# A change to a kernel

A Trainium2 kernel in raw Bass. Each change is traced through the code before it is run; then its result is given, and at the end why.

## The inputs

From the reference program:

~~~python
D_MODEL = 1024
BATCH = 1
SEQ = 512
DEPTH = 1
CHUNK = 64
Q_BLOCK = 128
POOL_WIDTH = D_MODEL // 2
POOL_WINDOWS = (2, 4, 8, 16)
N_POOL_GROUPS = len(POOL_WINDOWS)
POOL_GROUP = POOL_WIDTH // N_POOL_GROUPS
SB_HEAD_DIM = 64
SB_HEADS = (D_MODEL // 2) // SB_HEAD_DIM
SB_WIDTH = SB_HEADS * SB_HEAD_DIM
IN_WIDTH = POOL_WIDTH + 3 * SB_WIDTH
N_BRANCHES = 2
D_FF = 4 * D_MODEL
RMS_EPS = 1e-6
DEPTH_2 = 2
N_META = 16
N_A_LAYERS = DEPTH_2 // 2
N_B_LAYERS = DEPTH_2 - N_A_LAYERS
NORM_EPS = 1e-6
GDN_QK_HEADS = 8
GDN_V_HEADS = 16
GDN_DK = 128
GDN_DV = 128
GDN_CONV = 4
GDN_CHUNK = 64
GDN_QK_W = GDN_QK_HEADS * GDN_DK
GDN_V_W = GDN_V_HEADS * GDN_DV
GDN_CONV_W = 2 * GDN_QK_W + GDN_V_W
GDN_IN_W = GDN_CONV_W + GDN_V_W + 2 * GDN_V_HEADS
MLA_HEADS = 16
MLA_NOPE = 128
MLA_ROPE = 64
MLA_V = 128
MLA_Q_RANK = 256
MLA_KV_RANK = 128
MLA_QK = MLA_NOPE + MLA_ROPE
MLA_V_W = MLA_HEADS * MLA_V
MLA_IN_W = MLA_Q_RANK + MLA_V_W
ROPE_THETA = 10000.0
def setup_inputs(seed=0):
    out = dict(first_inputs(seed))
    for name, value in second_inputs(seed + 1).items():
        if name != "x":
            out[name + "_2"] = value
    return out
def setup_inputs(seed=0):
    import zlib
    import numpy as np
    out = dict(_drawn_inputs(seed))
    spreads = {}
    factors = {'pool_scale': 3.732,
     'b_gate': 8.0,
     'g_post_mix': 3.021,
     'g_pre_mlp': 3.278,
     'g_post_mlp': 3.426,
     'pre_norm_2': 2.696,
     'post_norm_2': 3.822,
     'gdn_out_norm_2': 5.064,
     'kv_norm_2': 5.725,
     'kv_latent_norm_2': 5.904,
     'mla_q_latent_norm_2': 8.0}
    for name, (base, spread) in spreads.items():
        noise = np.random.default_rng([zlib.crc32(name.encode()), seed]).standard_normal(out[name].shape)
        drawn = base * np.exp(spread * noise) if base else spread * noise
        out[name] = __import__('jax').numpy.asarray(drawn.astype(out[name].dtype))
    for name, factor in factors.items():
        out[name] = (out[name] * factor).astype(out[name].dtype)
    return out
~~~

## The kernel

This version passes the check below. Parts that the changes do not touch are left out, as marked.

~~~python
import concourse.bass as bass
import numpy as np
from concourse import mybir
from contextlib import ExitStack
F32 = mybir.dt.float32
FR = mybir.dt.float32r
BF16 = mybir.dt.bfloat16
ALU = mybir.AluOpType
ACT = mybir.ActivationFunctionType
AX = mybir.AxisListType
P = 128
D = 1024
KT = D // P
SEQ, META = 512, 16
T = META + SEQ
HALF = T // 2
PW = KT * P
RING = 4
AHEAD = 2
NG = 4
HG = 4
QUERY_TILES = (0, 2, 1, 3)
CHUNKS = 5
# ... lines 24 to 31 left out
P_GDN = P_FF + 64
P_KV = P_GDN + 64
P_MLA = P_KV + 5
# ... lines 35 to 57 left out
def two(ap):
    return ap.rearrange("p (a b) -> p a b", a=2)
def build(nc, A, out):
    ctx = ExitStack()
    with ctx:
        def sb(name, cols, dt=F32):
            return ctx.enter_context(nc.sbuf_tensor(name, [P, cols], dt))
# ... lines 65 to 68 left out
        X = sb("x_res", KT * T)[:].rearrange("p (k t) -> p k t", k=KT)
        x_home = nc.dram_tensor("x_home", (P, KT, T), F32).ap()
        mats = sb("mats", NMAT * P)[:].rearrange("p (m n) -> p m n", m=NMAT)
        cols = sb("cols", NCOL)
        conv_w = sb("conv_w", NG * 32)
        rows_ab = sb("rows_ab", 32)
        rope = sb("rope", 2 * T)[:].rearrange("p (a t) -> p a t", a=2)
        small = sb("small", 768)
        with nc.sbuf_tensor("wp_s", [P, 1024], FR) as wpt:
            wp_s = wpt[:].rearrange("p (h n) -> p h n", h=2)
        qs_f = sb("qs_f", 1024)
        with nc.sbuf_tensor("wba_s", [P, 2 * 256 + 96], FR) as wba_all:
            pass
        wba_f = sb("wba_f", 2 * 256 + 96)
        wba_s = wba_all[:, 0:512].rearrange("p (h k n) -> p h k n", h=2, k=KT)
# ... lines 84 to 91 stand in the diff
        F = sb("work", 9408)
        with nc.sbuf_tensor("y_split", [P, 2 * KT * T], FR) as yt:
            Y = yt[:].rearrange("p (h k t) -> p h k t", h=2, k=KT)
        OV = sb("ov", 2 * KT * T)
        with nc.sbuf_tensor("aux", [P, 3200], FR) as AUX:
            pass
        AX2 = sb("aux_f", 3200)
        wp_raw = small[:, 0:512]
        wba_raw = small[:, 512:768]
        krope = small[:, 0:T]
        PS = ctx.enter_context(nc.psum_tensor("ps", [P, 8, 512], F32))
        def acc2(b):
            return PS[:, b:b + 2, 0:HALF]
        def norm_scratch(t, base, n):
            v = [t[:, base + i * T:base + i * T + n] for i in range(6)]
            return dict(sq=v[0:2], sum=v[2], rs=v[3], tmp=v[4:6])
# ... lines 108 to 113 stand in the diff
        vt = vtf.rearrange("p (s c) -> p s c", s=4)
        aprob = F[:, 2048 + 8 * SEQ:2048 + 8 * SEQ + 1280]
        ABS, SPF = (ab0, ab1), (sp0, sp1)
        ge = (F[:, 8192:8704], F[:, 8704:9216])
        gate_home = [gates[:, m, :] for m in range(4)]
        gate_home += [qs_f[:, 0:SEQ], qs_f[:, SEQ:2 * SEQ], F[:, 7424:7936], AX2[:, 2560:3072]]
# ... lines 120 to 124 left out
        pa, pb, pc = (F[:, 4096 + i * (PADC + SEQ):4096 + (i + 1) * (PADC + SEQ)] for i in range(3))
# ... lines 126 to 134 left out
        accT = F[:, 0:KT * T].rearrange("p (k t) -> p k t", k=KT)
# ... lines 136 to 143 left out
        TN = [quad(OV, 2560 + 512 * c) for c in range(CHUNKS)]
        AT = [quad(OV, 5120 + 512 * c) for c in range(CHUNKS)]
        U = [quad(AX2, 512 * c) for c in range(CHUNKS)]
        S = quad(OV, 7680)
        CL = (quad(F, 8448), quad(AX2, 2560))
        QS = (quad(qs_f, 0), quad(qs_f, 512))
        C0 = QS
        VB, KD, R, VN, QD, SQO, RO = (quad(OV, 512 * i) for i in range(7))
        SD = quad(OV, 4112)
        zrow = (small[:, 0:T], wba_f[:, 0:T], F[:, 8448:8448 + T], AX2[:, 2560:2560 + T])
        zsig = OV[:, 3584:3584 + T]
# ... lines 155 to 162 stand in the diff
        al_e = OV[:, 3440:3456]
        ba_f = OV[:, 3456:3456 + T]
        spare = mats.rearrange("p m n -> p (m n)")
        PR = (spare[:, 1792:1792 + 272], OV[:, 0:T])
        PT = (OV[:, 528:912].rearrange("p (c n) -> p c n", c=3),
              OV[:, 912:1552].rearrange("p (c n) -> p c n", c=CHUNKS))
        rq = (OV[:, 528:1040], OV[:, 1040:1552])
        VT = OV[:, 1552:4112].rearrange("p (c n) -> p c n", c=CHUNKS)
        YM = yt[:, 4112:8208].rearrange("p (h k t) -> p h k t", h=2, k=4)
        mz = (qs_f[:, 0:SEQ], qs_f[:, SEQ:2 * SEQ], spare[:, 1280:1792], spare[:, 128:640])
        mzsig = wba_f[:, 0:SEQ]
        FILL = (5, 1)
        TAIL = (4, 6, 5, 1)
        sems = {}
        def sem(name):
            if name not in sems:
                sems[name] = ctx.enter_context(nc.semaphore(name))
            return sems[name]
# ... lines 181 to 183 left out
        used = sem("panel_used")
        def mat(i, n=P):
            return mats[0:n, i, 0:n]
        def col(name, i=0, n=P):
            return cols[0:n, COL[name] + i:COL[name] + i + 1]
        def turn(p, i, length):
            return p if i is None else p + i * length
        def split_high(act, p, i=None, length=0):
            s = p % RING
            rounds = 16 * (p // RING + 1)
            act.wait_ge(landed[s], rounds if i is None else rounds + i * (16 * length // RING))
            if p >= RING:
                act.wait_ge(used, turn(p - RING + 1, i, length))
            act.activation(wsp[:, s, 0, :], raw[:, s, :], ACT.Copy).then_inc(hi_ready, 1)
        def split_low(pool, p, i=None, length=0):
            s = p % RING
            pool.wait_ge(hi_ready, turn(p + 1, i, length))
            pool.tensor_tensor(wsp[:, s, 1, :], raw[:, s, :], wsp[:, s, 0, :].bitcast(F32),
                               ALU.subtract).then_inc(lo_ready, 1)
# ... lines 203 to 206 left out
        def mm3t(pe, b, wh, wl, x, k, start, stop):
            for a in range(2):
                c = slice(a * HALF, (a + 1) * HALF)
                last = mm3(pe, PS[:, b + a, 0:HALF], wh, wl, x[:, 0, k, c], x[:, 1, k, c], start, stop)
            return last
        def panel(p, kt):
            s = p % RING
            c = slice(kt * P, (kt + 1) * P)
            return wsp[:, s, 0, c], wsp[:, s, 1, c]
        def tile_512(pe, p, b, x, i=None, length=0, x_ready=None, signal=True):
            pe.wait_ge(lo_ready, turn(p + 1, i, length))
            for kt in range(KT):
                if x_ready is not None:
                    pe.wait_ge(*split_ready(x_ready, kt + 1))
                last = mm3(pe, PS[:, b, :], *panel(p, kt), x[:, 0, kt, META:T], x[:, 1, kt, META:T],
                           kt == 0, kt == KT - 1)
            last.then_inc(used, 1)
# ... lines 224 to 230 left out
        NORMS = ["n1", "nA", "n2", "nB", "n3", "nC", "n4", "nD"]
        SPLITS = ["n1", "n2", "n3", "n4", "n5"]
        ADDS = ["nA", "nB", "nC", "nD"]
        ON_PE = ["n2", "n3", "n4"]
        ON_DVE = ["n1", "nA", "nB", "nC", "nD"]
        def nth(tag, k, per=KT, among=NORMS):
            return per * among.index(tag) + k
        def split_ready(tag, k):
            return sem("norm_lo"), nth(tag, k, among=SPLITS)
        def added(tag, k):
            return sem("norm_added_pool" if k % 2 else "norm_added"), nth(tag, k // 2 + 1, KT // 2, among=ADDS)
        def squares_read(tag, k):
            if tag in ON_PE:
                return sem("norm_acc"), nth(tag, k + 1, among=ON_PE)
            return sem("norm_sum"), nth(tag, max(1, k), KT - 1, among=ON_DVE)
        def norm_square(act, tag, src, N, kt, ready=None):
            if ready is not None:
                act.wait_ge(*ready(kt))
            if kt >= 2:
                act.wait_ge(*squares_read(tag, kt - 2))
            act.activation(N["sq"][kt % 2], src(kt), ACT.Square).then_inc(sem("norm_sq"), 1)
        def norm_squares(act, tag, src, N, ready=None):
            for kt in range(KT):
                norm_square(act, tag, src, N, kt, ready)
        def norm_sum_step(dve, tag, N, kt):
            dve.wait_ge(sem("norm_sq"), nth(tag, kt + 1))
            if kt > 1:
                dve.wait_ge(*squares_read(tag, kt - 1))
            dve.tensor_tensor(N["sum"], N["sq"][0] if kt == 1 else N["sum"], N["sq"][kt % 2],
                              ALU.add).then_inc(sem("norm_sum"), 1)
        def norm_sum(dve, tag, N):
            for kt in range(1, KT):
                norm_sum_step(dve, tag, N, kt)
        def norm_mean(pe, tag, N, wide, b=4, m=MEAN_D):
            if tag in ON_PE:
                for kt in range(KT):
                    pe.wait_ge(sem("norm_sq"), nth(tag, kt + 1))
                    for a in range(2 if wide else 1):
                        w = HALF if wide else SEQ
                        last = pe.matmul(PS[:, b + a, 0:w], mat(m), N["sq"][kt % 2][:, a * w:(a + 1) * w],
                                         start=kt == 0, stop=kt == KT - 1)
                    last.then_inc(sem("norm_acc"), 1)
                return
            pe.wait_ge(*squares_read(tag, KT - 1))
            if wide:
                pe.matmul(PS[:, b, 0:HALF], mat(m), N["sum"][:, 0:HALF], start=True, stop=True)
                last = pe.matmul(PS[:, b + 1, 0:HALF], mat(m), N["sum"][:, HALF:T], start=True, stop=True)
            else:
                last = pe.matmul(PS[:, b, :], mat(m), N["sum"], start=True, stop=True)
            last.then_inc(sem("norm_mean"), 1)
        def norm_rsqrt(act, tag, N, wide, b=4):
            if tag in ON_PE:
                act.wait_ge(*squares_read(tag, KT - 1))
            else:
                act.wait_ge(sem("norm_mean"), nth(tag, 1, 1, among=ON_DVE))
            src = acc2(b) if wide else PS[:, b, :]
            dst = two(N["rs"]) if wide else N["rs"]
            act.activation(dst, src, ACT.Ln, bias=col("eps")).then_inc(sem("norm_ln"), 1)
            act.wait_ge(sem("norm_ln"), nth(tag, 1, 1))
            act.activation(N["rs"], N["rs"], ACT.Exp, scale=-0.5).then_inc(sem("norm_rs"), 1)
        def norm_apply(dve, tag, src, gain, N, lo_at, need=None):
            dve.wait_ge(sem("norm_rs"), nth(need or tag, 1, 1))
            for kt in range(KT + 1):
                if kt < KT:
                    if kt >= 2:
                        dve.wait_ge(*split_ready(tag, kt - 1))
                    dve.scalar_tensor_tensor(out=N["tmp"][kt % 2], in0=src(kt), scalar=col(gain, kt),
                                             in1=N["rs"], op0=ALU.mult, op1=ALU.mult)\
                       .then_inc(sem("norm_scaled"), 1)
                if kt:
                    dve.wait_ge(sem("norm_hi"), nth(tag, kt, among=SPLITS))
                    dve.tensor_tensor(lo_at(1, kt - 1), N["tmp"][(kt - 1) % 2],
                                      lo_at(0, kt - 1).bitcast(F32), ALU.subtract)\
                       .then_inc(sem("norm_lo"), 1)
        def norm_high(act, tag, N, at):
            for kt in range(KT):
                act.wait_ge(sem("norm_scaled"), nth(tag, kt + 1, among=SPLITS))
                act.activation(at(0, kt), N["tmp"][kt % 2], ACT.Copy).then_inc(sem("norm_hi"), 1)
        def norm_add(dve, tag, src, gain, N, c):
            dve.wait_ge(sem("norm_rs"), nth(tag, 1, 1))
            for kt in range(KT):
                if kt >= 2:
                    dve.wait_ge(*added(tag, kt - 2))
                dve.scalar_tensor_tensor(out=N["tmp"][kt % 2], in0=src(kt), scalar=col(gain, kt),
                                         in1=N["rs"], op0=ALU.mult, op1=ALU.mult)\
                   .then_inc(sem("norm_branch"), 1)
                if kt % 2 == 0:
                    dve.wait_ge(sem("norm_branch"), nth(tag, kt + 1, among=ADDS))
# ... lines 319 to 324 stand in the diff
                pool.tensor_tensor(X[:, kt, c], X[:, kt, c], N["tmp"][1], ALU.add)\
                    .then_inc(sem("norm_added_pool"), 1)
        REAL, ALL = slice(META, T), slice(0, T)
        def hs(c):
            return lambda part, kt: HS[:, part, kt, c]
# ... lines 330 to 349 left out
        def sigmoid(act, count, buf, out_ap):
            act.wait_ge(sem("sig_min"), count)
            act.activation(buf, buf, ACT.Ln, bias=1.0).then_inc(sem("sig_ln"), 1)
            act.wait_ge(sem("sig_ln"), count)
            act.activation(out_ap, buf, ACT.Exp, scale=-1.0).then_inc(sem("sigmoid"), 1)
# ... lines 355 to 365 left out
        def _(sp):
            for q in range(4):
                sp.dma_start(X[:, 2 * q:2 * q + 2, META:T], A["x"][:, 2 * q:2 * q + 2, :]).then_inc(sem(f"x_in{q}"), 16)
# ... lines 369 to 374 left out
            sp.dma_start(X[:, :, 0:META], A["meta"]).then_inc(sem("late_in"), 16)
            sp.dma_start(conv_w[:, :], A["conv"]).then_inc(sem("late_in"), 16)
            sp.dma_start(rows_ab[:, :], A["rows"]).then_inc(sem("late_in"), 16)
            sp.dma_start(rope, A["rope"]).then_inc(sem("late_in"), 16)
# ... lines 379 to 392 left out
        def _(pool):
# ... lines 394 to 399 left out
            pool.memset(F[:, 0:KT * SEQ], 0.0).then_inc(sem("acc_zero"), 1)
# ... lines 401 to 404 left out
            pool.memset(F[:, 0:KT * T], 0.0).then_inc(sem("acc_zero"), 1)
            def gdn_group(g, first):
# ... lines 407 to 416 left out
                def first_level(c):
# ... lines 418 to 423 left out
                    pool.tensor_tensor(C0[k % 2][0:n, :, 0:n], M[c][0:n, :, 0:n],
                                       mats[0:n, LEVEL, 0:n].unsqueeze(1).to_broadcast([n, HG, n]),
                                       ALU.mult).then_inc(sem("g_c0"), 1)
# ... lines 427 to 444 left out
                for s, (l, c) in enumerate(STEPS):
                    n = tokens(c)[1]
                    if s == 0 and not first:
# ... lines 448 to 450 left out
                    pool.tensor_tensor(CL[s % 2][0:n, :, 0:n], M[c][0:n, :, 0:n],
                                       mats[0:n, LEVEL + l, 0:n].unsqueeze(1).to_broadcast([n, HG, n]),
                                       ALU.mult).then_inc(sem("g_cl"), 1)
                    if s in (5, 9):
                        low(10 + (s - 5) // 4)
                if not first:
                    for j in range(12, 16):
                        low(j)
# ... lines 459 to 465 stand in the diff
            def mla_group(g, first):
                for j in range(MLA_FIRST if first else 12):
                    p, i, length = mla_panel(j, g)
                    split_low(pool, p + AHEAD, i, length)
            mla_loop(pool, mla_group)
            for t in range(4):
                split_low(pool, PANELS - 4 + AHEAD + t)
            norm_add_odd(pool, "nD", N2r, REAL)
        @block.scalar
        def _(act):
            act.preload_act_table_set("natural_log_exp_and_others")
            norm_squares(act, "n1", lambda k: X[:, k, REAL], N1, ready=lambda k: (sem(f"x_in{k // 2}"), 16))
            act.wait_ge(sem("consts_in"), 32)
            act.activation(ones_r[:, 0, :], mats[:, NEG_TRI, :], ACT.Copy).then_inc(sem("const_act"), 1)
            act.activation(ones_r[:, 1, :], mats[:, NEG_ONES, :], ACT.Copy).then_inc(sem("const_act"), 1)
            act.activation(mats_b[:, 0, :], mats[:, IDENT, :], ACT.Copy).then_inc(sem("const_act"), 1)
            act.activation(mats_b[:, 1, :], mats[:, MASK_SB, :], ACT.Copy).then_inc(sem("const_act"), 1)
            act.activation(mats_b[:, 2, :], mats[:, MASK_MLA, :], ACT.Copy).then_inc(sem("const_act"), 1)
# ... lines 484 to 488 left out
            act.activation(wp_s[:, 0, :], wp_raw, ACT.Copy).then_inc(sem("wp_hi"), 1)
            act.activation(wba_s[:, 0, :, :], wba_raw.rearrange("p (k n) -> p k n", k=KT), ACT.Copy)\
               .then_inc(sem("wp_hi"), 1)
            act.activation(wba_all[:, 512:608], mats[:, ONES, 0:96], ACT.Copy).then_inc(sem("wp_hi"), 1)
            for g in range(2):
                split_high(act, P_U + g + AHEAD)
            def pool_front(g):
                act.wait_ge(used, P_U + g + 1)
                if g:
                    act.wait_ge(sem("pool_lo"), g)
                act.activation(pa[:, PADC:], PS[:, POOL_BANKS[g], :], ACT.Copy).then_inc(sem("proj_ev"), 1)
# ... lines 500 to 503 left out
                act.activation(pool_c[g % 2][0], pool_r[g % 2], ACT.Copy).then_inc(sem("pool_hi"), 1)
            def pool_back(g):
                act.wait_ge(sem("pool_scaled"), g + 1)
                act.activation(Y[:, 0, g, REAL], pool_r[g % 2], ACT.Copy).then_inc(sem("pool_y"), 1)
# ... lines 508 to 512 left out
            def pair(i, first=False):
                front = P_PAIR + 5 * i
                for j, dst in enumerate((qf, kf, vf)):
                    if j == 2 or not first:
                        split_high(act, front + AHEAD + j)
                    act.wait_ge(used, front + j + 1)
# ... lines 519 to 641 left out
            act.dma_start(x_home, X).then_inc(sem("x_moved"), 16)
            def gdn_group(g, first):
# ... lines 644 to 665 left out
                    act.activation(two(l2r[t % 2]), acc2(6), ACT.Ln, bias=col("eps")).then_inc(sem("l2_ln"), 1)
                    act.wait_ge(sem("l2_ln"), c)
                    act.activation(l2r[t % 2], l2r[t % 2], ACT.Exp, scale=-0.5).then_inc(sem("l2_rs"), 1)
                def decays(c):
# ... lines 670 to 673 left out
                    for h in range(HG):
                        act.activation(e[:, h, :], PS[0:n, DECAY_BANK[c], h * P:h * P + n], ACT.Abs,
                                       scale=-1.0, bias=smg[0:n, 2, c, h:h + 1]).then_inc(sem("g_eabs"), 1)
# ... lines 677 to 726 left out
                for s, (l, c) in enumerate(STEPS):
# ... lines 728 to 735 left out
                    act.activation(QS[s % 2][0:rows, :, start:n],
                                   PS[0:rows, s % 2, :].rearrange("p (h n) -> p h n", h=HG)[:, :, start:n],
                                   ACT.Copy).then_inc(sem("g_qs"), 1)
                    if s in (5, 9):
                        split_ahead(10 + (s - 5) // 4)
                def norm_o(c):
# ... lines 742 to 746 left out
                    act.activation(RO[:, :, 0:n], bank(2, n), ACT.Ln, bias=col("eps")).then_inc(sem("g_oln"), 1)
# ... lines 748 to 750 left out
                def exp_z(t):
                    act.wait_ge(sem("z_copy"), gst(g, 4, t + 1))
                    if t:
                        act.wait_ge(sem("z_silu"), gst(g, 4, t))
                    act.activation(zsig, zrow[t], ACT.Exp, scale=-1.0).then_inc(sem("sig_exp"), 1)
                def sigmoid_z(t):
                    sigmoid(act, nth_z(g, t), zsig, zsig)
                def high_y(t):
                    act.wait_ge(sem("z_y0"), gst(g, 4, t + 1))
                    act.wait_ge(sem("z_y"), gst(g, 4, t + 1))
                    act.activation(YX[:, 0, t, :], zrow[t], ACT.Copy).then_inc(sem("z_hi"), 1)
                for c in range(CHUNKS):
                    n = tokens(c)[1]
                    at = gst(g, CHUNKS, c + 1)
                    if c:
# ... lines 766 to 768 left out
                        act.activation(QD[:, :, 0:n], bank(2, n), ACT.Exp).then_inc(sem("g_eg"), 1)
# ... lines 770 to 773 left out
                    act.activation(VN[0:n, :, :], PS[0:n, 3, :].rearrange("p (h n) -> p h n", h=HG),
                                   ACT.Copy).then_inc(sem("g_vns"), 1)
# ... lines 776 to 780 left out
                    act.activation(SQO[:, :, 0:n], bank(4, n), ACT.Square).then_inc(sem("g_sqo"), 1)
                    if c < 4:
                        sigmoid_z(c)
                norm_o(CHUNKS - 1)
                if first:
                    act.wait_ge(sem("x_moved"), 16)
                else:
                    p, i, length = gdn_panel(15, g)
                    act.wait_ge(used, turn(p + 1, i, length))
# ... lines 790 to 828 stand in the diff
                def split_ahead(j):
                    if j < last_panel:
                        p, i, length = mla_panel(j, g)
                        split_high(act, p + AHEAD, i, length)
                def exp_z(t):
                    act.wait_ge(sem("z_copy"), gst(g, 4, 16 + t + 1))
                    if t:
                        act.wait_ge(sem("z_silu"), gst(g, 4, 16 + t))
                    act.activation(mzsig, mz[t], ACT.Exp, scale=-1.0).then_inc(sem("sig_exp"), 1)
                split_ahead(0)
                act.wait_ge(sem("m_kn"), gst(g, 1, 1))
                for h in range(HG):
                    act.activation(two(KN[:, h, :]), acc2(2 * h), ACT.Copy).then_inc(sem("kn_ev"), 1)
                split_ahead(1)
                act.wait_ge(sem("z_y"), gst(g, 4, 16))
                if not first:
                    for t in range(4):
                        act.activation(YM[:, 0, t, :], mz[t], ACT.Copy).then_inc(sem("z_hi"), 1)
                split_ahead(2)
                p, i, length = mla_panel(2, g)
                act.wait_ge(used, turn(p + 1, i, length))
# ... lines 850 to 888 left out
            for t in range(4):
                act.activation(YM[:, 0, t, :], mz[t], ACT.Copy).then_inc(sem("z_hi"), 1)
# ... lines 891 to 895 left out
        def _(dve):
# ... lines 897 to 921 left out
            def pool_front(g):
                steps = g * (g + 1) // 2
                dve.wait_ge(sem("proj_ev"), g + 1)
                src, w = pa, 1
                for k in range(g + 1):
                    dst = (pb, pc)[k % 2]
# ... lines 928 to 932 left out
                    src, w = dst, 2 * w
# ... lines 934 to 1034 left out
            dve.memset(tiny[:, 8:9], 0.0).then_inc(sem("g_add"), 8)
# ... lines 1036 to 1062 left out
            def gdn_group(g, first):
# ... lines 1064 to 1112 left out
                def attend(c):
                    n = tokens(c)[1]
                    k = ORDER.index(c)
                    src = PS[0:META, 4, 2 * P:4 * P].rearrange("p (h n) -> p h n", h=2)[:, :, 0:META] \
# ... lines 1117 to 1135 left out
                    dve.tensor_copy(two(zrow[t]), acc2(6 if t else 0)).then_inc(sem("z_copy"), 1)
# ... lines 1137 to 1211 left out
                    dve.wait_ge(sem("z_copy"), gst(g, 4, t + 1))
# ... lines 1213 to 1232 left out
                    dve.wait_ge(sem("g_add"), gst(g, 8, m + 1 - 8))
                    dve.tensor_tensor(two(accT[:, m, :]), two(accT[:, m, :]), acc2(6), ALU.add)\
                       .then_inc(sem("g_add"), 1)
                for c in range(CHUNKS):
# ... lines 1237 to 1261 left out
                    if c < LATER:
                        if c:
                            dve.wait_ge(sem("g_su"), later)
                        for q in range(2):
                            dve.tensor_tensor(KD[0:n, 2 * q:2 * q + 2, :],
                                              PS[0:n, 0, q * P:(q + 1) * P].unsqueeze(1).to_broadcast([n, 2, P]),
                                              smg[0:n, 4, c, 2 * q:2 * q + 2].unsqueeze(2).to_broadcast([n, 2, P]),
                                              ALU.mult).then_inc(sem("g_kd"), 1)
                    if c:
# ... lines 1271 to 1275 left out
                        dve.tensor_tensor(by_pair(QD[:, :, 0:n]), by_pair(QD[:, :, 0:n]),
                                          pairs(QKV[:, 2:4, o:o + n], P, n), ALU.mult).then_inc(sem("g_qd"), 1)
# ... lines 1278 to 1281 left out
                    if c < LATER:
                        dve.wait_ge(sem("g_su"), gst(g, LATER, c + 1))
                        if c:
                            dve.wait_ge(sem("g_s1"), gst(g, LATER - 1, c))
                            dve.tensor_tensor(S, SD, bank(5, P, P), ALU.add).then_inc(sem("g_s"), 1)
# ... lines 1287 to 1299 left out
                low_y(3)
            mla_loop(dve, gdn_group)
            for m in range(8):
                if m % 2 == 0:
                    dve.wait_ge(used, P_KV - 4 + m // 2 + 1)
# ... lines 1305 to 1333 stand in the diff
                dve.wait_ge(sem("z_hi"), count)
                dve.tensor_tensor(YM[:, 1, t, :], mz[t], YM[:, 0, t, :].bitcast(F32), ALU.subtract)\
                   .then_inc(sem("z_lo"), 1)
            def mla_group(g, first):
                def panel_used(j):
                    p, i, length = mla_panel(j, g)
                    dve.wait_ge(used, turn(p + 1, i, length))
# ... lines 1341 to 1345 left out
                for q in range(2):
                    if q:
                        dve.wait_ge(sem("qr_done"), gst(g, 2, 1))
                    dve.scalar_tensor_tensor(out=rq[0], in0=PS[:, 5 + q, :], scalar=float(192 ** -0.5),
                                             in1=rope[:, 0, META:T], op0=ALU.mult, op1=ALU.mult)\
                       .then_inc(sem("qr_t"), 1)
                    dve.scalar_tensor_tensor(out=rq[1], in0=PS[:, (7 + q) % 8, :], scalar=float(192 ** -0.5),
                                             in1=rope[:, 1, META:T], op0=ALU.mult, op1=ALU.mult)\
                       .then_inc(sem("qr_t"), 1)
                    dve.wait_ge(sem("qr_t"), gst(g, 4, 2 * q + 2))
                    dve.tensor_tensor(QR[:, q, :], rq[0], rq[1], ALU.add)\
                       .then_inc(sem("qr_done"), 1)
                if not first:
                    for t in range(4):
# ... lines 1360 to 1366 stand in the diff
                    dve.tensor_tensor(mz[t], mz[t], mzsig, ALU.mult).then_inc(sem("z_silu"), 1)
                def gate_y(t):
                    dve.wait_ge(sem("z_silu"), gst(g, 4, 16 + t + 1))
                    dve.wait_ge(sem("m_oev"), gst(g, 16, 4 * t + 4))
                    dve.tensor_tensor(mz[t], QN[:, t, :], mz[t], ALU.mult).then_inc(sem("z_y"), 1)
                def add_out(m):
                    if m % 2:
                        panel_used(7 + m // 2)
                    else:
                        dve.wait_ge(sem("out_half"), gst(g, 4, 4 * (NG - 1) + m // 2 + 1 - 4))
# ... lines 1377 to 1379 left out
                for u in range(17):
# ... lines 1381 to 1404 left out
                    if u:
# ... lines 1406 to 1410 left out
                        if b:
                            src, dst = PS[:, 2, 0:P * (i + 1)], PT[1][:, 1:i + 2, :]
                        else:
                            src, dst = PS[:, 0, 0:P * (i + 2)], PT[0][:, 0:i + 2, :]
                        dve.tensor_copy(dst, src.rearrange("p (c n) -> p c n", n=P)).then_inc(sem("m_pts"), 1)
# ... lines 1416 to 1421 left out
            for m in range(8):
                if m % 2 == 0:
                    dve.wait_ge(used, PANELS - 4 + m // 2 + 1)
# ... lines 1425 to 1430 left out
        def _(pe):
# ... lines 1432 to 1590 left out
            def gdn_group(g, first):
                def ready(j):
# ... lines 1593 to 1617 left out
                def grams(b, c, t):
                    o, n = tokens(c)
                    for q in range(2):
                        if c == 0:
                            dst = PS[0:n, 4, (t + q) * P:(t + q) * P + n]
                        else:
                            at = (2 * ((c - 1) % 2) + q) * P
                            dst = PS[:, b + (c - 1) // 2, at:at + P]
# ... lines 1626 to 1641 left out
                    pe.wait_ge(sem("z_copy"), gst(g, 4, 0))
                    pe.wait_ge(sem("g_add"), gst(g, 8, 0))
# ... lines 1644 to 1738 left out
                        pe.wait_ge(sem("z_copy"), gst(g, 4, 1))
# ... lines 1740 to 1753 left out
                        pe.wait_ge(sem("z_copy"), gst(g, 4, 2))
# ... lines 1755 to 1773 left out
                            pe.wait_ge(sem("z_copy"), gst(g, 4, t))
# ... lines 1775 to 1786 left out
                        pe.wait_ge(sem("z_copy"), gst(g, 4, 4))
                    else:
                        pe.wait_ge(sem("g_add"), gst(g, 8, m))
# ... lines 1790 to 1860 left out
            pe.wait_ge(sem("g_vb"), CHUNKS * NG)
            pe.wait_ge(sem("g_oln"), CHUNKS * NG)
            for t in range(4):
                pe.wait_ge(lo_ready, P_KV - 4 + t + 1)
                for half in range(2):
                    m = 2 * t + half
                    if m >= 2:
                        pe.wait_ge(sem("g_add"), 8 * NG + m - 1)
                    for kt in range(4):
                        if m == 0:
# ... lines 1871 to 1898 stand in the diff
                def panel_split(j):
                    p, i, length = mla_panel(j, g)
                    pe.wait_ge(lo_ready, turn(p + 1, i, length))
                def part(j, kt):
                    return panel(mla_panel(j, g)[0], kt)
                def fill_z(t, half):
                    if half == 0:
                        panel_split(3 + t)
                        if t >= 2:
                            pe.wait_ge(sem("z_copy"), gst(g, 4, 16 + t - 1))
# ... lines 1909 to 1911 left out
                    if half:
                        last.then_inc(used, 1)
                def fill_out(m):
                    if m % 2 == 0:
                        panel_split(7 + m // 2)
                    if m < 2:
                        pe.wait_ge(sem("z_copy"), gst(g, 4, 16 + 3 + m))
                    else:
                        pe.wait_ge(sem("m_add"), gst(g, 8, m - 1))
                    for kt in range(4):
                        if m == 0:
                            pe.wait_ge(sem("z_lo"), gst(g, 4, 16 - 4 + kt + 1))
                        last = mm3(pe, PS[:, FILL[m % 2], :], *part(7 + m // 2, 4 * (m % 2) + kt),
                                   YM[:, 0, kt, :], YM[:, 1, kt, :], kt == 0, kt == 3)
                    last.then_inc(used if m % 2 else sem("out_half"), 1)
                def fill(k):
                    if k < 8:
                        fill_z(k // 2, k % 2)
                    elif not first:
                        fill_out(k - 8)
                panel_split(0)
                if not first:
# ... lines 1934 to 1939 stand in the diff
                        c = slice(a * HALF, (a + 1) * HALF)
                        last = mm3(pe, PS[:, 2 * h + a, 0:HALF], *part(0, h), ckv[:, 0, c], ckv[:, 1, c],
                                   True, True)
                last.then_inc(sem("m_kn"), 1)
                s = P_MLA % RING
                for c in range(CHUNKS):
                    o = tokens(c)[0]
                    pe.wait_ge(sem("kn_ev"), gst(g, 4, c // 2 + 1))
# ... lines 1948 to 1953 stand in the diff
                    if q:
                        pe.wait_ge(sem("v_ev"), gst(g, 5, 5))
                    for h in range(HG):
                        b = (5 + h) % 8 if q == 0 else 1 + h
                        if b == 0:
                            pe.wait_ge(sem("v_ev"), gst(g, 5, 1))
                        for kt in range(2):
                            last = mm3(pe, PS[:, b, :], *part(1 + q, 2 * h + kt),
                                       cq[:, 0, kt, :], cq[:, 1, kt, :], kt == 0, kt == 1)
                    last.then_inc(used, 1)
# ... lines 1964 to 1967 left out
                for u in range(18):
# ... lines 1969 to 1987 left out
                    if 1 <= u <= 16:
# ... lines 1989 to 1994 left out
                        for c in range(i + 2):
                            o, n = tokens(c)
                            if b:
                                dst = PS[0:n, 3, 0:P] if c == 0 else PS[:, 2, (c - 1) * P:c * P]
                            else:
                                dst = PS[0:n, 0, c * P:(c + 1) * P]
# ... lines 2001 to 2015 left out
                pe.matmul(PS[:, 7, 0:2], part(j, 0)[0], cq[:, 0, 0, 0:2],
                          start=True, stop=True).then_inc(used, 1)
# ... lines 2018 to 2033 left out
def host_layout(inp):
# ... lines 2035 to 2113 left out
    rope = np.stack([np.tile(cos, (4, 1)), np.tile(np.concatenate([-sin, sin]), (2, 1))], axis=1)
# ... lines 2115 to 2133 left out
~~~

## The check

Each version is built for the chip and then run in the instruction-level simulator with its race detector on. The run must end, and the outputs must be finite and agree with the reference within bounds. A version can fail by a data race, a semaphore race, a deadlock, NaN or inf, wrong values, a read of memory that it has not written, or a refusal by the build. The simulator fills memory that was never written with NaN and refuses most reads of bytes that still belong to an earlier tile.

## Change 1, to the kernel above

~~~diff
--- before.py
+++ after.py
@@ -84,8 +84,10 @@
         ones_r = sb("ones_r", 2 * P, FR)[:].rearrange("p (m n) -> p m n", m=2)
         mats_b = sb("mats_b", 3 * P, BF16)[:].rearrange("p (m n) -> p m n", m=3)
         HS = sb("h_split", 2 * KT * T, FR)[:].rearrange("p (h k t) -> p h k t", h=2, k=KT)
-        sm = sb("sm", 6 * CHUNKS * 16)[:].rearrange("p (a c n) -> p a c n", a=6, c=CHUNKS)
-        smg = sb("smg", 6 * CHUNKS * HG)[:].rearrange("p (a c n) -> p a c n", a=6, c=CHUNKS)
+        sm_all = sb("sm", 6 * CHUNKS * (16 + HG))
+        sm = sm_all[:, 0:6 * CHUNKS * 16].rearrange("p (a c n) -> p a c n", a=6, c=CHUNKS)
+        smg = sm_all[:, 6 * CHUNKS * 16:].rearrange("p (a c n) -> p a c n", a=6, c=CHUNKS)
+        gate_rs = sm_all[:, 0:SEQ]
         cwg = sb("cwg", 32)
         negb = sb("negb", 16)
         tiny = sb("tiny", 16)
@@ -108,6 +110,7 @@
         N1 = norm_scratch(F, 6208, SEQ)
         N2 = norm_scratch(OV, 0, T)
         N2r = norm_scratch(OV, 0, SEQ)
+        NK = norm_scratch(F, 4224, T)
         gates = F[:, 0:8192].rearrange("p (m t) -> p m t", m=16)
         att = F[:, 2048:8192].rearrange("p (m t) -> p m t", t=SEQ)
         qf, kf, vf, vtf, ab0, ab1, sp0, sp1 = (att[:, i, :] for i in range(8))
@@ -155,8 +158,11 @@
         KN = F[:, 4224:4224 + 4 * T].rearrange("p (h t) -> p h t", h=HG)
         QN = F[:, 6336:6336 + 4 * SEQ].rearrange("p (h t) -> p h t", h=HG)
         QR = F[:, 8384:8384 + 2 * SEQ].rearrange("p (h t) -> p h t", h=2)
-        rt = (OV[:, 2400:2400 + T], OV[:, 2930:2930 + T])
-        rk = (OV[:, 3600:3600 + T], OV[:, 5000:5000 + T])
+        rt = (F[:, 7392:7392 + T], F[:, 7920:7920 + T])
+        rk = (F[:, 8448:8448 + T], wba_f[:, 0:T])
+        qlat = tuple(v[:, 0:SEQ] for v in NK["tmp"])
+        qsq = tuple(v[:, 0:SEQ] for v in NK["sq"])
+        qrs = NK["sum"][:, 0:SEQ]
         ckv = AUX[:, 0:2 * T].rearrange("p (h t) -> p h t", h=2)
         cq = AUX[:, 2 * T:2 * T + 4 * SEQ].rearrange("p (h k t) -> p h k t", h=2, k=2)
         ba_e = OV[:, 3200:3440].rearrange("p (a c n) -> p a c n", a=3, c=CHUNKS)
@@ -319,6 +325,14 @@
                     dve.tensor_tensor(X[:, kt, c], X[:, kt, c], N["tmp"][0], ALU.add)\
                        .then_inc(sem("norm_added"), 1)
             dve.wait_ge(*added(tag, KT - 1))
+        def gained_high(act, tag, kt, dst, src, gain, ready=None):
+            if ready is not None:
+                act.wait_ge(*ready)
+            act.activation(dst, src, ACT.Copy, scale=col(gain, kt)).then_inc(sem("norm_hi"), 1)
+        def gained_low(dve, tag, kt, dst, src, gain, hi):
+            dve.wait_ge(sem("norm_hi"), nth(tag, kt + 1, among=SPLITS))
+            dve.scalar_tensor_tensor(out=dst, in0=src, scalar=col(gain, kt), in1=hi.bitcast(F32),
+                                     op0=ALU.mult, op1=ALU.subtract).then_inc(sem("norm_lo"), 1)
         def norm_add_odd(pool, tag, N, c):
             for kt in range(1, KT, 2):
                 pool.wait_ge(sem("norm_branch"), nth(tag, kt + 1, among=ADDS))
@@ -459,7 +473,7 @@
             mla_loop(pool, gdn_group)
             for t in range(4):
                 split_low(pool, P_KV - 4 + AHEAD + t)
-            norm_add_odd(pool, "nC", N2, ALL)
+            norm_add_odd(pool, "nC", NK, ALL)
             pool.memset(F[:, 0:KT * T], 0.0).then_inc(sem("acc_zero"), 1)
             for p in range(P_KV + AHEAD, P_MLA + AHEAD):
                 split_low(pool, p)
@@ -790,39 +804,50 @@
                 for t in range(4):
                     high_y(t)
             mla_loop(act, gdn_group)
-            for t in range(4):
-                split_high(act, P_KV - 4 + AHEAD + t)
+            def square_out(k):
+                norm_square(act, "nC", lambda m: accT[:, m, :], NK, k, lambda m: (sem("g_add"), 8 * NG + m + 1))
+            split_high(act, P_KV - 2)
+            split_high(act, P_KV - 1)
+            for k in range(6):
+                square_out(k)
+                if k % 2:
+                    split_high(act, P_KV + k // 2)
             act.wait_ge(used, P_KV)
-            act.dma_start(X, x_home).then_inc(sem("x_moved"), 16)
-            norm_squares(act, "nC", lambda k: accT[:, k, :], N2, ready=lambda k: (sem("g_add"), 8 * (NG + 1)))
-            norm_rsqrt(act, "nC", N2, True)
-            norm_squares(act, "n4", lambda k: X[:, k, :], N2, ready=lambda k: added("nC", k))
-            norm_rsqrt(act, "n4", N2, True)
-            split_high(act, P_KV + AHEAD)
-            norm_high(act, "n4", N2, hs(ALL))
-            act.wait_ge(used, P_KV + 1)
-            act.activation(two(N2["sq"][0]), acc2(0), ACT.Square).then_inc(sem("lat_act"), 1)
+            for q in range(4):
+                act.dma_start(X[:, 2 * q:2 * q + 2, :], x_home[:, 2 * q:2 * q + 2, :]).then_inc(sem(f"x_in{q}"), 16)
+            square_out(6)
+            square_out(7)
+            norm_rsqrt(act, "nC", NK, True)
+            split_high(act, P_KV + 3)
+            for k in range(KT):
+                gained_high(act, "n4", k, Y[:, 0, k, :], X[:, k, :], "kv_norm", ready=added("nC", k))
+                norm_square(act, "n4", lambda m: X[:, m, :], NK, k)
+            for k in range(KT):
+                gained_high(act, "n5", k, HS[:, 0, k, REAL], X[:, k, REAL], "pre_norm_1")
+            norm_rsqrt(act, "n4", NK, True, b=6)
+            split_high(act, P_KV + 4)
+            act.wait_ge(sem("lat_dve"), 1)
+            act.activation(NK["sq"][0], rt[1], ACT.Square).then_inc(sem("lat_act"), 1)
+            split_high(act, P_KV + 5)
             act.wait_ge(sem("lat_pe"), 1)
-            act.activation(two(rt[0]), acc2(6), ACT.Ln, bias=col("eps")).then_inc(sem("lat_act"), 1)
+            act.activation(two(rt[0]), acc2(0), ACT.Ln, bias=col("eps")).then_inc(sem("lat_act"), 1)
             act.wait_ge(sem("lat_act"), 2)
             act.activation(rt[0], rt[0], ACT.Exp, scale=-0.5).then_inc(sem("lat_act"), 1)
-            act.wait_ge(sem("lat_dve"), 1)
+            act.wait_ge(sem("lat_dve"), 6)
+            act.activation(qsq[0], qlat[0], ACT.Square).then_inc(sem("lat_act"), 1)
+            act.wait_ge(sem("lat_dve"), 7)
             act.activation(ckv[:, 0, :], rt[1], ACT.Copy).then_inc(sem("lat_act"), 1)
-            split_high(act, P_KV + AHEAD + 1)
-            split_high(act, P_KV + AHEAD + 2)
-            act.wait_ge(used, P_KV + 3)
-            norm_high(act, "n5", N2, hs(ALL))
+            act.activation(gate_rs, NK["rs"][:, META:T], ACT.Copy).then_inc(sem("lat_act"), 1)
+            split_high(act, P_KV + 6)
+            act.wait_ge(sem("lat_dve"), 9)
+            act.activation(qsq[1], qlat[1], ACT.Square).then_inc(sem("lat_act"), 1)
+            act.wait_ge(sem("lat_pe"), 2)
+            act.activation(qrs, PS[:, 3, :], ACT.Ln, bias=col("eps")).then_inc(sem("lat_act"), 1)
+            act.wait_ge(sem("lat_act"), 8)
+            act.activation(qrs, qrs, ACT.Exp, scale=-0.5).then_inc(sem("lat_act"), 1)
             for t in range(2):
-                split_high(act, P_KV + AHEAD + 3 + t)
-                act.wait_ge(used, P_KV + 3 + t + 1)
-                act.activation(N2r["sq"][t], PS[:, t, :], ACT.Square).then_inc(sem("lat_act"), 1)
-            act.wait_ge(sem("lat_pe"), 2)
-            act.activation(N2r["rs"], PS[:, 4, :], ACT.Ln, bias=col("eps")).then_inc(sem("lat_act"), 1)
-            act.wait_ge(sem("lat_act"), 7)
-            act.activation(N2r["rs"], N2r["rs"], ACT.Exp, scale=-0.5).then_inc(sem("lat_act"), 1)
-            for t in range(2):
-                act.wait_ge(sem("lat_dve"), 6 + 2 * t)
-                act.activation(cq[:, 0, t, :], N2r["tmp"][t], ACT.Copy).then_inc(sem("lat_act"), 1)
+                act.wait_ge(sem("lat_dve"), 10 + 2 * t)
+                act.activation(cq[:, 0, t, :], qlat[t], ACT.Copy).then_inc(sem("lat_act"), 1)
             SCALE = float(192 ** -0.5)
             def mla_group(g, first):
                 last_panel = MLA_FIRST if first else 12
@@ -1305,29 +1330,60 @@
                 dve.wait_ge(sem("g_add"), 8 * (NG - 1) + m + 1)
                 dve.tensor_tensor(two(accT[:, m, :]), two(accT[:, m, :]), acc2(2 * (m % 2)), ALU.add)\
                    .then_inc(sem("g_add"), 1)
-            dve.wait_ge(sem("x_moved"), 32)
-            norm_sum(dve, "nC", N2)
-            norm_add(dve, "nC", lambda k: accT[:, k, :], "post_norm_0", N2, ALL)
+                if m >= 2:
+                    norm_sum_step(dve, "nC", NK, m - 1)
+            norm_sum_step(dve, "nC", NK, 7)
+            def low_kv(k):
+                gained_low(dve, "n4", k, Y[:, 1, k, :], X[:, k, :], "kv_norm", Y[:, 0, k, :])
+            def low_in(k):
+                gained_low(dve, "n5", k, HS[:, 1, k, REAL], X[:, k, REAL], "pre_norm_1", HS[:, 0, k, REAL])
+            dve.wait_ge(sem("norm_rs"), nth("nC", 1, 1))
+            for k in range(KT):
+                if k >= 2:
+                    dve.wait_ge(*added("nC", k - 2))
+                dve.scalar_tensor_tensor(out=NK["tmp"][k % 2], in0=accT[:, k, :], scalar=col("post_norm_0", k),
+                                         in1=NK["rs"], op0=ALU.mult, op1=ALU.mult)\
+                   .then_inc(sem("norm_branch"), 1)
+                if k % 2 == 0:
+                    dve.wait_ge(sem(f"x_in{k // 2}"), 32)
+                    dve.wait_ge(sem("norm_branch"), nth("nC", k + 1, among=ADDS))
+                    dve.tensor_tensor(X[:, k, :], X[:, k, :], NK["tmp"][0], ALU.add).then_inc(sem("norm_added"), 1)
+                else:
+                    if k > 1:
+                        low_kv(k - 2)
+                    low_kv(k - 1)
+            low_kv(KT - 1)
             dve.memset(tiny[:, 8:9], 0.0).then_inc(sem("m_add"), 8)
-            norm_apply(dve, "n4", lambda k: X[:, k, :], "kv_norm", N2, hs(ALL))
+            for k in range(6):
+                low_in(k)
+            dve.wait_ge(used, P_KV + 3)
+            dve.wait_ge(sem("norm_rs"), nth("n4", 1, 1))
+            dve.tensor_tensor(two(rt[1]), acc2(0), two(NK["rs"]), ALU.mult).then_inc(sem("lat_dve"), 1)
+            low_in(6)
+            low_in(7)
+            dve.tensor_tensor(two(rk[0]), acc2(2), two(rope[:, 0, :]), ALU.mult).then_inc(sem("lat_dve"), 1)
+            dve.tensor_tensor(two(rk[1]), acc2(4), two(rope[:, 1, :]), ALU.mult).then_inc(sem("lat_dve"), 1)
+            dve.wait_ge(sem("lat_dve"), 3)
+            dve.tensor_tensor(rk[0], rk[0], rk[1], ALU.add).then_inc(sem("lat_dve"), 1)
+            dve.wait_ge(sem("lat_dve"), 4)
+            dve.tensor_tensor(krope, rk[0], NK["rs"], ALU.mult).then_inc(sem("lat_dve"), 1)
+            def scaled_latent(t):
+                dve.wait_ge(used, P_KV + 3 + t + 1)
+                dve.tensor_tensor(qlat[t], PS[:, 6 + t, :], NK["rs"][:, META:T], ALU.mult).then_inc(sem("lat_dve"), 1)
+            scaled_latent(0)
             dve.wait_ge(sem("lat_act"), 3)
-            dve.scalar_tensor_tensor(out=two(rt[1]), in0=acc2(0), scalar=col("kv_latent_norm"), in1=two(rt[0]),
+            dve.scalar_tensor_tensor(out=rt[1], in0=rt[1], scalar=col("kv_latent_norm"), in1=rt[0],
                                      op0=ALU.mult, op1=ALU.mult).then_inc(sem("lat_dve"), 1)
-            dve.wait_ge(sem("lat_act"), 4)
+            dve.wait_ge(sem("lat_act"), 5)
             dve.tensor_tensor(ckv[:, 1, :], rt[1], ckv[:, 0, :].bitcast(F32), ALU.subtract)\
                .then_inc(sem("lat_dve"), 1)
-            dve.wait_ge(used, P_KV + 3)
-            dve.tensor_tensor(two(rk[0]), acc2(2), two(rope[:, 0, :]), ALU.mult).then_inc(sem("lat_dve"), 1)
-            dve.tensor_tensor(two(rk[1]), acc2(4), two(rope[:, 1, :]), ALU.mult).then_inc(sem("lat_dve"), 1)
-            dve.wait_ge(sem("lat_dve"), 4)
-            dve.tensor_tensor(krope, rk[0], rk[1], ALU.add).then_inc(sem("lat_dve"), 1)
-            norm_apply(dve, "n5", lambda k: X[:, k, :], "pre_norm_1", N2, hs(ALL), need="n4")
+            scaled_latent(1)
             for t in range(2):
-                dve.wait_ge(sem("lat_act"), 8)
-                dve.scalar_tensor_tensor(out=N2r["tmp"][t], in0=PS[:, t, :], scalar=col("q_latent_norm", t),
-                                         in1=N2r["rs"], op0=ALU.mult, op1=ALU.mult).then_inc(sem("lat_dve"), 1)
-                dve.wait_ge(sem("lat_act"), 9 + t)
-                dve.tensor_tensor(cq[:, 1, t, :], N2r["tmp"][t], cq[:, 0, t, :].bitcast(F32), ALU.subtract)\
+                dve.wait_ge(sem("lat_act"), 9)
+                dve.scalar_tensor_tensor(out=qlat[t], in0=qlat[t], scalar=col("q_latent_norm", t),
+                                         in1=qrs, op0=ALU.mult, op1=ALU.mult).then_inc(sem("lat_dve"), 1)
+                dve.wait_ge(sem("lat_act"), 10 + t)
+                dve.tensor_tensor(cq[:, 1, t, :], qlat[t], cq[:, 0, t, :].bitcast(F32), ALU.subtract)\
                    .then_inc(sem("lat_dve"), 1)
             dve.wait_ge(sem("acc_zero"), 3)
             def low_y(t, count):
@@ -1360,7 +1416,7 @@
                         low_y(t, gst(g, 4, 16 - 4 + t + 1))
                 def copy_z(t):
                     panel_used(3 + t)
-                    dve.tensor_copy(mz[t], PS[:, FILL[t % 2], :]).then_inc(sem("z_copy"), 1)
+                    dve.tensor_tensor(mz[t], PS[:, FILL[t % 2], :], gate_rs, ALU.mult).then_inc(sem("z_copy"), 1)
                 def silu_z(t):
                     dve.wait_ge(sem("z_copy"), gst(g, 4, 16 + t + 1))
                     dve.wait_ge(sem("sigmoid"), nth_mz(g, t))
@@ -1871,28 +1927,32 @@
                             pe.wait_ge(sem("z_lo"), 4 * NG - 4 + kt + 1)
                         last = mm3t(pe, 2 * half, *panel(P_KV - 4 + t, 4 * half + kt), YX, kt, kt == 0, kt == 3)
                 last.then_inc(used, 1)
-            norm_mean(pe, "nC", N2, True)
-            norm_mean(pe, "n4", N2, True)
+            norm_mean(pe, "nC", NK, True)
             pe.wait_ge(lo_ready, P_KV + 3)
-            pe.wait_ge(sem("norm_rs"), nth("n4", 1, 1))
+            pe.wait_ge(sem("norm_rs"), nth("nC", 1, 1))
             for kt in range(KT):
                 pe.wait_ge(*split_ready("n4", kt + 1))
                 for t in range(3):
-                    last = mm3t(pe, 2 * t, *panel(P_KV + t, kt), HS, kt, kt == 0, kt == KT - 1)
+                    last = mm3t(pe, 2 * t, *panel(P_KV + t, kt), Y, kt, kt == 0, kt == KT - 1)
                     if kt == KT - 1:
                         last.then_inc(used, 1)
+                pe.wait_ge(sem("norm_sq"), nth("n4", kt + 1))
+                for a in range(2):
+                    last = pe.matmul(PS[:, 6 + a, 0:HALF], mat(MEAN_D), NK["sq"][kt % 2][:, a * HALF:(a + 1) * HALF],
+                                     start=kt == 0, stop=kt == KT - 1)
+                last.then_inc(sem("norm_acc"), 1)
+            pe.wait_ge(sem("norm_ln"), nth("n4", 1, 1))
+            tile_512(pe, P_KV + 3, 6, HS, x_ready="n5")
             pe.wait_ge(sem("lat_act"), 1)
             for a in range(2):
-                last = pe.matmul(PS[:, 6 + a, 0:HALF], mat(MEAN_128), N2["sq"][0][:, a * HALF:(a + 1) * HALF],
+                last = pe.matmul(PS[:, a, 0:HALF], mat(MEAN_128), NK["sq"][0][:, a * HALF:(a + 1) * HALF],
                                  start=True, stop=True)
             last.then_inc(sem("lat_pe"), 1)
-            pe.wait_ge(sem("lat_dve"), 2)
-            for t in range(2):
-                tile_512(pe, P_KV + 3 + t, t, HS, x_ready="n5" if t == 0 else None)
-            pe.wait_ge(sem("lat_act"), 6)
+            tile_512(pe, P_KV + 4, 7, HS)
+            pe.wait_ge(sem("lat_act"), 7)
             pe.wait_ge(sem("lat_dve"), 5)
             for t in range(2):
-                last = pe.matmul(PS[:, 4, :], mat(MEAN_256), N2r["sq"][t], start=t == 0, stop=t == 1)
+                last = pe.matmul(PS[:, 3, :], mat(MEAN_256), qsq[t], start=t == 0, stop=t == 1)
             last.then_inc(sem("lat_pe"), 1)
             pe.wait_ge(sem("lat_dve"), 9)
             def mla_group(g, first):
@@ -1934,6 +1994,8 @@
                     pe.wait_ge(sem("z_copy"), gst(g, 4, 16))
                     pe.wait_ge(sem("m_add"), gst(g, 8, 0))
                 for h in (2, 3, 0, 1):
+                    if h == 1 and first:
+                        pe.wait_ge(sem("lat_act"), 8)
                     if h == 0 and not first:
                         pe.wait_ge(sem("m_oev"), gst(g, 16, 0))
                     for a in range(2):
@@ -1948,6 +2010,8 @@
                     last = mm3(pe, PS[:, c, :], ckv[:, 0, o:o + P], ckv[:, 1, o:o + P],
                                wsp[:, s, 0, 512:1024], wsp[:, s, 1, 512:1024], True, True)
                 last.then_inc(used, 1)
+                if first:
+                    pe.wait_ge(sem("lat_dve"), 13)
                 for q in range(2):
                     panel_split(1 + q)
                     pe.wait_ge(sem("kn_ev"), gst(g, 4, 4))
~~~

### Trace

1. The hunks, in order.
- `sm` and `smg` become views of one 600-column `sm_all`; `gate_rs` is its columns 0:512.
- `NK = norm_scratch(F, 4224, T)`: sq at 4224 and 4752, sum 5280, rs 5808, tmp 6336 and 6864, ending at 7392.
- `rt`, `rk` move to F 7392, 7920, 8448 and `wba_f`; `qlat`, `qsq`, `qrs` alias NK.
- New helpers `gained_high` (norm_hi) and `gained_low` (norm_hi wait, norm_lo increment).
- Pool: `norm_add_odd` for nC takes NK.
- Act: squares of nC run between panel splits; X comes back in four DMAs on `x_in{q}`; n4 and n5 highs and the n4 squares read X directly; latent steps are recounted on lat_act.
- DVE: nC sums move into the add loop; the nC add is interleaved with `low_kv`; latent steps are recounted on lat_dve.
- `copy_z` multiplies by `gate_rs`.
- PE: the n4 mean moves into the kv projection loop, banks 6 and 7; q latents use banks 6 and 7, mean 256 uses bank 3; two new waits in `mla_group`.

2. Storage of `sm_all`. Growth is nil: 480 + 120 = 600 columns. `gate_rs` overlaps `sm` and the first 32 columns of `smg`. Its writer is Act, after `act.wait_ge(sem("lat_dve"), 9)`'s predecessor `lat_dve` 7, which DVE reaches only after its group work. No suspicion remains on the DVE reads.

3. NK over F. Does an nC square overwrite group data still being read? The first square waits `g_add` 8*NG + 1 = 33. The counter starts at 8 from `memset(tiny...)`, gains 8 in each of groups 1 to 3 (32), and add m=0 of the tail gives 33. That add follows the last output projection's first half, which depends on the last group's results. `accT` itself is F 0:4224, disjoint from NK. The lines that place `M` and `QKV` are left out, so only this ordering is shown.

4. nC squares and sums. Act does squares 0 and 1, then `split_high(act, P_KV)`. Square 2 waits norm_sum for step 1. DVE issues `norm_sum_step(..., m - 1)` at m=2, that is step 1, after add 2, and it needs squares 0 and 1, whose adds are done. Square 4 waits step 2, issued at m=3 and needing square 2, whose add is m=2. The last trip, square 7, waits step 5, issued at m=6. DVE's step 6 at m=7 needs square 6, which Act issues after `act.wait_ge(used, P_KV)`; PE uses panel P_KV-1 for m=6 and 7, and its m=7 needs only `g_add` 8*NG+6, that is add 5. DVE waits `used` P_KV at m=6, before any of this. It closes without a cycle.

5. The panel splits there: P_KV, P_KV+1, P_KV+2 wait used P_KV-3, P_KV-2, P_KV-1. Squares 1, 3, 5 need adds 1, 3, 5, which need used P_KV-3, P_KV-2, P_KV-1. The same panels are met. Pool's lows for P_KV-2 to P_KV+1 precede its `norm_add_odd`, and Act has issued all of these highs.

6. X reload. Each `x_in{q}` holds 16 from the first load and reaches 32. DVE waits 32 at even k; Pool's odd k follows norm_branch k+1, issued by DVE after the wait for the same q = k // 2. Act reads X only after `added("nC", k)`. That closes.

7. The n4 phase on Act: for each k, `gained_high(act, "n4", k, ...)`, then `norm_square(act, "n4", ..., NK, k)`. For k=0 and 1 the square has no wait on the reader. For k=2 it runs `act.wait_ge(*squares_read(tag, kt - 2))`; n4 is in ON_PE, so the wait is norm_acc at 8*2 + 1 = 17. Who brings norm_acc from 16 to 17? `norm_mean` for n2 and n3 give 16, and its n4 call is removed. The 17th comes from the new loop, `last.then_inc(sem("norm_acc"), 1)` at kt=0.

8. When can PE enter that loop? First `pe.wait_ge(lo_ready, P_KV + 3)`. `split_low` adds one per panel and panel p gives p + 1, as `tile_512` confirms, so P_KV+3 is panel P_KV+2's low. On Pool that low is the first trip of `for p in range(P_KV + AHEAD, P_MLA + AHEAD)`, which stands after `norm_add_odd(pool, "nC", NK, ALL)` and the memset. The four lows before it end at P_KV+1, which gives P_KV+2 only.

9. When does `norm_add_odd` end? Its last trip, kt=7, waits `norm_branch` nth("nC", 8), the increment of DVE's multiply at k=7. Does DVE reach k=7 without Act going past square 2?
- k=0: multiply, wait x_in0, add.
- k=1: multiply, `low_kv(0)`; needs high 0. Met.
- k=2: multiply and add.
- k=3: multiply, `low_kv(1)`, `low_kv(2)`; needs high 2, which Act issues before square 2, after `added("nC", 2)`. Met.
- k=4: waits added 2, multiply and add.
- k=5: waits added 3 (Pool's kt=3, reached after norm_branch 4, met), multiply (branch 6), then `low_kv(3)`, which waits norm_hi nth("n4", 4) = 28.

10. High 3 is Act's `gained_high` at k=3, which sits behind square 2 in Act's queue. A waiting instruction holds back the ones after it; the Trainium skill states that ScalarE's queue is strict FIFO. So the chain is: Act's square 2 waits norm_acc 17; PE waits lo_ready P_KV+3; Pool waits norm_branch 8 of nC at kt=7; DVE waits norm_hi 28 at k=5; Act holds high 3 behind square 2. The cycle is closed.

11. Could anything break it? norm_hi could be reached by another tag: its only other increments are `norm_high` for earlier tags and the n5 highs, which come later on Act. Of the printed lines, lo_ready rises only in `split_low`. norm_branch is raised for nC only in this DVE loop. Before the change the lows did not share a loop with the branch adds: DVE finished `norm_add` for all eight k first, so Pool passed kt=7 independently of Act's n4 squares. No way out is found.

12. The remaining places come after the stop: the latent counts. lat_dve: 1 (rt), 2 and 3 (rk), 4, 5 (krope), 6 (qlat 0), 7 (rt scaled), 8 (ckv low), 9 (qlat 1), 10 to 13 (cq). lat_act: 1 square, 2 Ln, 3 Exp, 4 qsq 0, 5 ckv, 6 gate_rs, 7 qsq 1, 8 Ln, 9 Exp, 10 and 11 cq. The waits agree with these.

13. Weighing. The cycle of step 10 depends on program order and semaphore counts alone, so it occurs on every schedule, with Act, PE, Pool and DVE all stopped. Nothing in steps 2 to 6 fails earlier on the printed lines. The forecast is a deadlock in the nC and n4 interleave.

Verdict before the run: it deadlocks (chance of passing: 3 in 100).

### Result

The version deadlocked.

~~~text
DeadlockException: Deadlock detected!
simulate(): machine quiescent with 32 timeline(s) still parked — deadlock:
  core 0 I-11907: parked on SemWait { wait: SyncWait { sync_type: semaphore, id: 105, ant_name: Some("lo_ready"), wait_mode: sem_ge_imm, wait_value: Some(179), wait_reg: None }, receive_overhead_ns: 12 }
  core 0 I-13431: parked on SemWait { wait: SyncWait { sync_type: semaphore, id: 105, ant_name: Some("lo_ready"), wait_mode: sem_ge_reg, wait_value: None, wait_reg: Some("SP_tmp_95") }, receive_overhead_ns: 0 }
  core 0 I-2815: parked on SemWait { wait: SyncWait { sync_type: semaphore, id: 159, ant_name: Some("norm_acc"), wait_mode: sem_ge_imm, wait_value: Some(17), wait_reg: None }, receive_overhead_ns: 8 }
[cut]
~~~

## Trying a fix

Steps 8 to 10 found this cycle. I-2815, on `norm_acc` 17, is Act's square 2; I-11907, on `lo_ready` 179, is likely PE's wait for P_KV + 3. The rest is cut. Panel P_KV + 2's low must precede Pool's odd adds; its high already does.

~~~diff
--- before.py
+++ after.py
@@ -472,9 +472,9 @@
                         low(j)
             mla_loop(pool, gdn_group)
-            for t in range(4):
+            for t in range(5):
                 split_low(pool, P_KV - 4 + AHEAD + t)
             norm_add_odd(pool, "nC", NK, ALL)
             pool.memset(F[:, 0:KT * T], 0.0).then_inc(sem("acc_zero"), 1)
-            for p in range(P_KV + AHEAD, P_MLA + AHEAD):
+            for p in range(P_KV + AHEAD + 1, P_MLA + AHEAD):
                 split_low(pool, p)
             def mla_group(g, first):
~~~

Act issues high P_KV + 2 after square 5, which needs no odd add, so Pool's fifth low completes and PE enters the loop. PE trip k then needs low k; squares 2 to 7 need trips 0 to 5, and each low is issued in time. The panel total and order stay. The risk is a second fault in the unexercised latent part, such as a hidden reader of the `gate_rs` or NK bytes; the printed counts there agree. Chance of passing: 80 in 100.

The patched version passed the check.

The pass confirms that the cycle is gone and that no second fault in the latent part stops the simulator; the patched version was not run on a chip. The patch cures the fault and keeps all of the change. The fifth low puts a wait on `hi_ready` in front of the odd adds, but that wait cannot close a cycle: its high already precedes the nC `norm_rsqrt` in Act's queue, and every odd add depends on that `norm_rsqrt` through `norm_branch`. The two edited lines belong together: with only the first, panel P_KV + 2 would be split low twice, and with only the second, never. The try says that this low must precede Pool's odd adds, which is stricter than needed: by the printed code it must precede only the last of them, kt=7, where Pool stopped.

## Why change 1 failed

The deciding rule comes from the code's waits and the order of each queue: an increment that stands behind a blocked wait never comes. The Trainium skill says that the ScalarE and VectorE queues are strict FIFO. In the earlier kernel PE took the n4 mean before the panel wait, and DVE finished `norm_add` without needing any n4 high. A chip would hang too (not run).

The trace in hindsight. Steps 8 to 10 hold and decided it: four lows leave lo_ready one short of what PE's loop needs, and norm_hi stays at 27 of 28. The Pool and DVE members of the cycle rest on the code. Step 3 rested partly on left-out lines (group adds, the homes of `M` and `QKV`), and step 2 on unseen readers of `sm`. The patched version's pass settles those doubts for the simulator only, and it agrees with the latent counts in step 12.

To carry over. When a reduction on one engine is moved into a loop gated by another counter, follow that gate back through each queue in program order, and check that no producer stands behind an instruction waiting on the reduction.
